# A change to a kernel

A Trainium2 kernel in raw Bass. Each change is traced through the code before it is run; then its result is given, and at the end why.

## The inputs

From the reference program:

~~~python
D_MODEL = 1024
BATCH = 1
SEQ = 1024
DEPTH = 1
HEAD_DIM = 64
BLOCK = 128
WINDOW = 128
A_Q_HEADS = 8
A_KV_HEADS = 2
A_GROUP = A_Q_HEADS // A_KV_HEADS
B_HEADS = 8
N_BRANCHES = 2
ROPE_THETA = 10000.0
RMS_EPS = 1e-6
_ffn_raw = (8 * D_MODEL + 2) // 3
D_FF = ((_ffn_raw + 255) // 256) * 256
A_Q_W = A_Q_HEADS * HEAD_DIM
A_KV_W = A_KV_HEADS * HEAD_DIM
B_W = B_HEADS * HEAD_DIM
GATE_W = N_BRANCHES * D_MODEL
IN_SPLITS = [A_Q_W, A_KV_W, A_KV_W, B_W, B_W, B_W, B_HEADS, GATE_W]
IN_OFFSETS = list(np.cumsum(IN_SPLITS)[:-1])
IN_W = int(sum(IN_SPLITS))
N_ADA = 6
kernel_name = "hybrid_swa_sink_fox_gated_block"
_drawn_inputs = setup_inputs
def setup_inputs(seed: int = 0) -> dict:
    key = jax.random.key(seed)
    ks = jax.random.split(key, 20)
    f32 = jnp.float32
    nrm = lambda k, shape, s: jax.random.normal(k, shape, f32) * s
    x = nrm(ks[0], (BATCH, SEQ, D_MODEL), 1.0)
    c = nrm(ks[1], (BATCH, D_MODEL), 1.0)
    positions = jnp.broadcast_to(jnp.arange(SEQ, dtype=jnp.int32), (BATCH, SEQ))
    w_ada = nrm(ks[2], (DEPTH, D_MODEL, N_ADA * D_MODEL), 0.5 * D_MODEL ** -0.5)
    b_ada = nrm(ks[3], (DEPTH, N_ADA * D_MODEL), 0.01)
    g_pre_mix = 1.0 + nrm(ks[4], (DEPTH, D_MODEL), 0.05)
    g_post_mix = 1.0 + nrm(ks[5], (DEPTH, D_MODEL), 0.05)
    w_in = nrm(ks[6], (DEPTH, D_MODEL, IN_W), D_MODEL ** -0.5)
    b_f = 1.0 + nrm(ks[7], (DEPTH, B_HEADS), 0.1)
    sinks = nrm(ks[8], (DEPTH, A_Q_HEADS), 0.5)
    w_branch_a = nrm(ks[9], (DEPTH, A_Q_W, D_MODEL), A_Q_W ** -0.5)
    w_branch_b = nrm(ks[10], (DEPTH, B_W, D_MODEL), B_W ** -0.5)
    w_out = nrm(ks[11], (DEPTH, D_MODEL, D_MODEL), D_MODEL ** -0.5)
    g_pre_ffn = 1.0 + nrm(ks[12], (DEPTH, D_MODEL), 0.05)
    g_post_ffn = 1.0 + nrm(ks[13], (DEPTH, D_MODEL), 0.05)
    w_ffn_in = nrm(ks[14], (DEPTH, D_MODEL, 2 * D_FF), D_MODEL ** -0.5)
    w_ffn_out = nrm(ks[15], (DEPTH, D_FF, D_MODEL), D_FF ** -0.5)
    return {"x": x, "c": c, "positions": positions, "w_ada": w_ada, "b_ada": b_ada,
            "g_pre_mix": g_pre_mix, "g_post_mix": g_post_mix, "w_in": w_in, "b_f": b_f,
            "sinks": sinks, "w_branch_a": w_branch_a, "w_branch_b": w_branch_b,
            "w_out": w_out, "g_pre_ffn": g_pre_ffn, "g_post_ffn": g_post_ffn,
            "w_ffn_in": w_ffn_in, "w_ffn_out": w_ffn_out}
def setup_inputs(seed=0):
    import zlib
    import numpy as np
    out = dict(_drawn_inputs(seed))
    spreads = {}
    factors = {'b_ada': 3.299, 'b_f': 4.09, 'sinks': 8.0, 'g_post_ffn': 2.702}
    for name, (base, spread) in spreads.items():
        noise = np.random.default_rng([zlib.crc32(name.encode()), seed]).standard_normal(out[name].shape)
        drawn = base * np.exp(spread * noise) if base else spread * noise
        out[name] = __import__('jax').numpy.asarray(drawn.astype(out[name].dtype))
    for name, factor in factors.items():
        out[name] = (out[name] * factor).astype(out[name].dtype)
    return out
~~~

## The kernel

This version passes the check below. Parts that the changes do not touch are left out, as marked.

~~~python
from contextlib import ExitStack
import math
import concourse.bass as bass
from concourse import mybir
F32 = mybir.dt.float32
F32R = mybir.dt.float32r
BF16 = mybir.dt.bfloat16
I32 = mybir.dt.int32
ALU = mybir.AluOpType
ACT = mybir.ActivationFunctionType
P = 128
HALF = 64
NT = 512
# ... lines 14 to 19 left out
BR_BANK = (4, 5, 6, 3)
TERMS = ((0, 0), (0, 1), (1, 0))
def hybrid_layer(nc, x, c, positions, w_ada, b_ada, g_pre_mix, g_post_mix, w_in, b_f, sinks,
                 w_branch_a, w_branch_b, w_out, g_pre_ffn, g_post_ffn, w_ffn_in, w_ffn_out,
                 inv_freq, out):
    S, D = x.shape[1], x.shape[2]
    NTOK = S // P
    KD = D // P
    CH = S // NT
    FT = w_ffn_out.shape[1] // P
    DFF = FT * P
    HD = HALF
    A_Q, A_KV, B_H = sinks.shape[1], 2, b_f.shape[1]
# ... lines 33 to 35 left out
    C_QB = C_VA + A_KV * HD
    C_KB = C_QB + B_H * HD
    C_VB = C_KB + B_H * HD
    C_F = C_VB + B_H * HD
    C_G = C_F + B_H
    VB_W, VA_W = B_H * HD, A_KV * HD
    WV = VB_W + B_H + VA_W
    SM = 1.0 / math.sqrt(HD)
    assert (S, D, HD, VB_W, A_Q, B_H) == (1024, 1024, 64, 512, 8, 8)
    oT_dram = nc.dram_tensor("oT_dram", (8, P, S), F32, kind="Internal").ap()
# ... lines 46 to 48 left out
    KB = 1024
    def at(name, off, shape, dt=F32):
        return nc.alloc_sbuf_tensor_at(name, shape, dt, offset=base + off)
# ... lines 52 to 61 left out
    ones = small("ones", [P, P])
# ... lines 63 to 65 left out
    pcols = small("pcols", [P, 88])
# ... lines 67 to 83 left out
    credit = small("credit", [P, 8])
# ... lines 85 to 92 left out
    R0 = W0 + 24 * KB
    R_SIZE = nc.sbuf_usable_end - base - R0
    assert R_SIZE >= int(128.5 * KB), R_SIZE
    act_hl = [at(f"act_{s}", H0 + i * 32 * KB, [P, KD, S], F32R) for i, s in enumerate(("hi", "lo"))]
    wraw = at("wraw", W0, [P, 2, KD, P])
    w_hl = [at(f"w_{s}", W0 + (1 + i) * 8 * KB, [P, 2, KD, P], F32R) for i, s in enumerate(("hi", "lo"))]
    CS = 72 * KB + 8 * KD * WV
# ... lines 100 to 124 left out
    row_at = [107 * KB, CS + 8 * KB, 104 * KB, 108 * KB, 85 * KB, 79 * KB, 72 * KB, 32 * KB]
    s_row = [at(f"s_row{i}", R0 + o, [P, 2, (i + 1) * P]) for i, o in enumerate(row_at)]
    rope_at = (R0 + CS + 8 * KB, R0 + 100 * KB)
    rope_ab = [[at(f"rope_{s}{n}", o + 2 * i * KB, [P, NT]) for i, s in enumerate("ab")] for n, o in enumerate(rope_at)]
    ostage = [at(f"ostage{i}", R0 + CS + (12 + 2 * i) * KB, [P, NT]) for i in range(2)]
# ... lines 130 to 149 stand in the diff
    SLOTS = 6
    HELD = 3
    w2_at = [R0 + 96 * KB, W0, W0 + 12 * KB, H0, H0 + 12 * KB, H0 + 24 * KB]
    ah_at = [R0 + CS + 8 * KB] + [o + 8 * KB for o in w2_at[1:]]
    w2_hl = [[at(f"w2_{s}{n}", o + 4 * i * KB, [P, D], F32R) for i, s in enumerate(("hi", "lo"))]
# ... lines 155 to 160 left out
    A_T, B_P = 2 * NTOK, 4
    NG = 2 * A_T + B_P * 3 * NTOK
    N_S = A_T + B_P * NTOK
    def step0(pb):
        return 2 * A_T + 3 * NTOK * pb
# ... lines 166 to 170 left out
    o_step = [2 * t + 1 for t in range(A_T)]
# ... lines 172 to 193 left out
    def stored(u):
        return u if u < A_T else A_T + (u - A_T) // 2
    UNIT_PAIR = {0: 0, 2: 1, 3: 2, 4: 3}
    chunks = [(n, ch) for n in range(5) for ch in range(CH)]
# ... lines 198 to 204 stand in the diff
        return 1 if j >= 14 and (j - 14) % 4 == 1 else 7
    def chunk_dst(j):
        n, ch = chunks[j]
        cols = slice(ch * NT, (ch + 1) * NT)
# ... lines 209 to 212 left out
        return [a[:, cols] for a in (kb_hl, qb_hl)[(n - 5) % 2][(n - 5) // 2 % 2]]
    def rope_slot(j):
        return 1 if j >= 2 and j % 2 == 0 else 0
    fills = {8: ([-4], -3), 9: ([-2], -1), 10: (list(range(8)), 11), 11: ([12, 13, 14, 15], 16),
             12: ([17, 18, 19, 20], 21), 13: ([22, 23, 24, 25], 26)}
# ... lines 218 to 223 stand in the diff
        for s, gp in enumerate(steps):
            mm_at[gp].append((j, 3 * KD * s // len(steps), 3 * KD * (s + 1) // len(steps)))
# ... lines 226 to 233 stand in the diff
    N_ADA = 4 * KD
    def h_bank(g):
        return g % 4 if g < 2 * KD else 2 + g % 2
# ... lines 237 to 241 left out
    def free_slot(eng, m):
        half, j = divmod(m - SLOTS, FT)
        if j < FT - HELD:
            eng.wait_ge(slot_used, (FT - HELD) * half + j + 1)
        else:
            eng.wait_ge(z_ready, 4 * half + 4)
# ... lines 248 to 252 left out
    with ExitStack() as ctx:
        PS = ctx.enter_context(nc.psum_tensor("PS", [P, 8, NT], F32))
        def sem(name):
            return ctx.enter_context(nc.semaphore(name))
# ... lines 257 to 259 left out
        ada2_in = [sem("ada2_in0"), sem("ada2_in1")]
        wv_in = [sem(f"wv_in{k}") for k in range(KD)]
        w_in_s = [sem("w_in_s0"), sem("w_in_s1")]
# ... lines 263 to 265 left out
        ada_used, ada_taken, acc_ready = sem("ada_used"), sem("ada_taken"), sem("acc_ready")
        ada_prod = sem("ada_prod")
# ... lines 268 to 275 left out
        w_hi_ok, w_split = sem("w_hi_ok"), sem("w_split")
        proj_ready, proj_hi, proj_taken = sem("proj_ready"), sem("proj_hi"), sem("proj_taken")
        rope_sum, rope_hi, rope_done = sem("rope_sum"), sem("rope_hi"), sem("rope_done")
        s_ready, s_taken, p_ready, norm_ok = sem("s_ready"), sem("s_taken"), sem("p_ready"), sem("norm_ok")
        grp_ready, grp_hi, grp_lo = sem("grp_ready"), sem("grp_hi"), sem("grp_lo")
# ... lines 281 to 287 stand in the diff
        wo_hi_ok, wo_split, m_hi_ok, m_split = sem("wo_hi_ok"), sem("wo_split"), sem("m_hi_ok"), sem("m_split")
        gcol_ok, diag_ok, grow_ready, grow_ok = sem("gcol_ok"), sem("diag_ok"), sem("grow_ready"), sem("grow_ok")
# ... lines 290 to 303 left out
        w_in_v = w_in[0].rearrange("(k p) n -> p k n", p=P)
        w_ada_v = w_ada[0].rearrange("(k p) n -> p k n", p=P)
        w_out_v = w_out[0].rearrange("(k p) n -> k p n", p=P)
        w_a_v = w_branch_a[0].rearrange("(f g d) n -> f d g n", f=2, d=HD)
        w_b_v = w_branch_b[0].rearrange("(k p) n -> p k n", p=P)
# ... lines 309 to 312 left out
        UNIT = 48
        @block.sync
        def _(sp):
# ... lines 316 to 337 left out
            def load_unit(n):
# ... lines 339 to 342 left out
                elif n < 5:
                    for f, col in enumerate((C_QA + UNIT_PAIR[n] * HD, C_QA + (UNIT_PAIR[n] + 4) * HD)):
                        sp.dma_start(wraw[:, n % 2, :, f * HD:(f + 1) * HD],
                                     w_in_v[:, :, col:col + HD]).then_inc(w_in_s[n % 2], 16 + 16 * f)
                else:
                    col = (C_KB, C_QB)[(n - 5) % 2] + (n - 5) // 2 * P
                    sp.dma_start(wraw[:, n % 2], w_in_v[:, :, col:col + P]).then_inc(w_in_s[n % 2], UNIT)
            def load_forget(pb):
                if pb == 0:
                    sp.wait_ge(cum_taken, CH)
                    sp.dma_start(ncum_dram, ncum[:, :]).then_inc(cum_out, 16)
                    sp.wait_ge(cum_out, 16)
                    sp.wait_ge(proj_taken, N_ROPE)
                else:
                    sp.wait_ge(s_taken, A_T + NTOK * pb)
# ... lines 358 to 362 left out
                load_unit(n)
            load_forget(1)
# ... lines 365 to 401 stand in the diff
                sp.wait_ge(x1_ok, t + 1)
                sp.dma_start(x1_dram[t], x1[:, t % 2]).then_inc(x1_out[t % 2], 16)
                if t + 2 < NTOK:
                    sp.dma_start(xr[:, t % 2], x_v[t + 2]).then_inc(xr_in[t % 2], 16)
            with sp.Fori(0, FT - 1) as it:
                for j in range(2):
                    n = N_FF + 2 + j
                    sp.wait_ge(w_split, it * 2 + (n - 1))
                    sp.dma_start(wraw[:, n % 2], w_fi_v[:, :, bass.ds(it * P + (P + j * DFF), P)])\
                        .then_inc(w_in_s[n % 2], UNIT)
            sp.wait_ge(xn_ok, 2 + NTOK)
            for m in range(DOWN):
# ... lines 414 to 416 left out
                if m == 1:
                    sp.wait_ge(ff_ready, 4 * FT)
                    for i in range(2):
                        sp.wait_ge(x1_out[i], 16 * (NTOK // 2))
# ... lines 421 to 433 left out
        def _(pool):
# ... lines 435 to 462 left out
            def split_unit(slot, loads, n, att=False):
                pool.wait_ge(w_in_s[slot], loads)
                if not att:
                    take_wait()
                pool.tensor_copy(w_hl[0][:, slot], wraw[:, slot]).then_inc(w_hi_ok, 1)
                pool.wait_ge(w_hi_ok, n + 1)
# ... lines 469 to 477 stand in the diff
                pool.wait_ge(proj_taken, j + 1)
                pool.tensor_tensor(a[:, :], a[:, :], b[:, :], ALU.add).then_inc(rope_sum, 1)
                pool.wait_ge(rope_sum, j + 1)
                pool.tensor_copy(hi, a[:, :]).then_inc(rope_hi, 1)
                pool.wait_ge(rope_hi, j + 1)
                pool.tensor_tensor(lo, a[:, :], hi.bitcast(F32), ALU.subtract).then_inc(rope_done, 1)
# ... lines 484 to 500 left out
            for gp in range(-4, NG):
                for r in range(N_S):
                    if s_step[r] + 2 == gp:
                        normalise(r)
                for j in evac_at[gp]:
                    if j < N_ROPE:
# ... lines 507 to 526 stand in the diff
                cols = slice(half * NT, (half + 1) * NT)
                pool.wait_ge(h_tmp, g + 1)
                pool.tensor_tensor(act_hl[1][:, k, cols], htmp2[:, g % 2], act_hl[0][:, k, cols].bitcast(F32), ALU.subtract)\
# ... lines 530 to 539 left out
            for m in range(DOWN):
                n = m % SLOTS
                cols = slice(NT * (m // FT), NT * (m // FT) + NT)
                pool.wait_ge(ah_hi_ok, m + 1)
                pool.tensor_tensor(ah_hl[n][1][:, :], act_ff[:, m % FT, cols], ah_hl[n][0][:, :].bitcast(F32),
                                   ALU.subtract).then_inc(ah_split, 1)
# ... lines 546 to 549 left out
        def _(act):
# ... lines 551 to 562 left out
            def h_hi_part(g, scale, shift):
                act.wait_ge(xt_ready, g + 1)
                k, half = g % KD, g // KD % 2
# ... lines 566 to 632 left out
            def out_send(u):
                if u < A_T:
                    a, i = u // NTOK, u % NTOK
                    act.wait_ge(o_taken, u + 1)
                    act.dma_start(oT_dram[2 * a:2 * a + 2, :, i * P:(i + 1) * P].rearrange("l p n -> p l n"),
                                  ostage[u % 2][:, 0:2 * P].rearrange("p (l n) -> p l n", l=2)).then_inc(o_out[u % 2], 16)
                elif u % 2 == 1:
                    st = stored(u)
                    pb, g = (st - A_T) // 2, (st - A_T) % 2
                    act.wait_ge(o_taken, u + 1)
                    act.dma_start(oT_dram[4 + pb, :, g * NT:(g + 1) * NT], ostage[st % 2][:, :]).then_inc(o_out[st % 2], 16)
# ... lines 644 to 647 left out
            for gp in range(-4, NG + 2):
                if 0 <= gp < NG:
                    group_hi(gp)
                for u, at_step in enumerate(o_step):
# ... lines 652 to 658 stand in the diff
                for r in range(N_S):
                    if s_step[r] + 1 == gp:
                        exps(r)
# ... lines 662 to 694 stand in the diff
                for hb in range(2):
                    act.wait_ge(grow_ready, 2 * i + hb + 1)
                    nc.scalar.activation(grow[:, i, hb * NT:(hb + 1) * NT], PS[:, 6 + hb], ACT.Copy).then_inc(grow_ok, 1)
            def y_squares(t):
# ... lines 699 to 702 left out
                else:
                    act.wait_ge(m_split, 2 * KD)
# ... lines 705 to 736 left out
            def down_hi(m):
                n = m % SLOTS
                cols = slice(NT * (m // FT), NT * (m // FT) + NT)
# ... lines 740 to 766 left out
        def _(dve):
            step = [0]
            def link(ins):
# ... lines 770 to 781 stand in the diff
                nc.vector.tensor_scalar(var[:, cols], ssq[:, cols], 1.0 / D, EPS, ALU.mult, ALU.add).then_inc(var_ok, 1)
                dve.wait_ge(rms_ok, half + 1)
                nc.vector.reciprocal(rstd[:, cols], rms[:, cols]).then_inc(rstd_ok, 1)
            dve.wait_ge(bc_in, 64)
            link(nc.vector.tensor_scalar(nsink[:, :], sinkb[:, :], -1.0, None, ALU.mult))
            dve.wait_ge(prow_ready, 1)
            nc.vector.tensor_copy(pcols[:, :], PS[:, 5, 0:88]).then_inc(pcols_ok, 1)
            dve.wait_ge(pcols_ok, 1)
            for j in range(4):
                dve.wait_ge(ada_in[j % 2], 16 * (j // 2 + 1))
                if j >= 2:
                    dve.wait_ge(ada_used, j - 1)
# ... lines 794 to 808 left out
            def h_lo_part(g, scale, shift, tmp):
                k, half = g % KD, g // KD % 2
# ... lines 811 to 814 left out
                cols = slice(half * NT, (half + 1) * NT)
# ... lines 816 to 835 left out
            def rope_products(j):
                bank, ch = chunk_bank(j), chunks[j][1]
                cols = slice(ch * NT, (ch + 1) * NT)
# ... lines 839 to 864 left out
            def score_stat(r):
                is_a, a, i = score_parts(r)
                src = banks(r)
# ... lines 868 to 912 left out
            def out_add(u):
# ... lines 914 to 918 left out
                else:
                    half = slice(0, HALF) if u % 2 == 0 else slice(HALF, P)
# ... lines 921 to 961 left out
            for gp in range(-4, NG + 1):
                if 0 <= gp < NG:
                    group_lo(gp)
                for u, at_step in enumerate(o_step):
                    if at_step + 1 == gp:
                        out_add(u)
# ... lines 968 to 974 stand in the diff
                for r in range(N_S):
                    if s_step[r] + 2 == gp:
                        denominator(r)
# ... lines 978 to 1019 stand in the diff
            nc.vector.tensor_tensor(gm_col[:, KD:2 * KD], adac[:, 5 * KD:6 * KD], pcols[:, 10 * KD:11 * KD], ALU.mult)
            link(nc.vector.scalar_tensor_tensor(out=a_ffn[:, :], in0=adac[:, 4 * KD:5 * KD], scalar=1.0,
                                                in1=pcols[:, 9 * KD:10 * KD], op0=ALU.add, op1=ALU.mult))
# ... lines 1023 to 1030 left out
            def residual(t):
                b = y_bank(t)
                dve.wait_ge(y_sq, t + 1)
                nc.vector.tensor_scalar(var[:, 8 + t:9 + t], ssq[:, 8 + t:9 + t], 1.0 / D, EPS, ALU.mult, ALU.add).then_inc(y_var, 1)
# ... lines 1035 to 1099 left out
        def _(pe):
            def product(out_ap, lhs, rhs, first, last):
                for i, (a, b) in enumerate(TERMS):
                    ins = nc.tensor.matmul(out_ap, lhs[a], rhs[b], start=first and i == 0, stop=last and i == 2)
                return ins
# ... lines 1105 to 1127 left out
            def values(t):
                cols = slice(t * P, (t + 1) * P)
# ... lines 1130 to 1150 left out
            def project(j, first, end):
                n, ch = chunks[j]
                bank = chunk_bank(j)
                if first == 0:
                    pe.wait_ge(w_split, n + 1)
                    if j == 0:
                        pe.wait_ge(h_lo, 2 * KD)
                    elif j in (5, 6):
                        pe.wait_ge(v_taken, 2 * NTOK)
                    elif j == 7:
                        pe.wait_ge(cum_taken, CH)
                    elif 8 <= j < 10:
                        pe.wait_ge(proj_taken, j - 3)
                    elif j == 10:
                        pe.wait_ge(proj_taken, 8)
                    elif j > 10 and chunk_bank(j) == 1:
                        pe.wait_ge(s_taken, A_T + NTOK * ((j - 14) // 4 + 1))
                    elif j > 10:
                        pe.wait_ge(proj_taken, j - 1 if chunk_bank(j - 1) == 1 else j)
                for m in range(first, end):
                    k, (a, b) = m // 3, TERMS[m % 3]
                    ins = nc.tensor.matmul(PS[:, bank], w_hl[a][:, n % 2, k], act_hl[b][:, k, ch * NT:(ch + 1) * NT],
                                           start=(m == 0), stop=(m == 3 * KD - 1))
                if end == 3 * KD:
                    ins.then_inc(proj_ready, 1)
            def cumulate(cc):
                if cc == 0:
                    pe.wait_ge(nlf_ok, 1)
                    pe.wait_ge(v_taken, 2 * NTOK)
# ... lines 1180 to 1249 left out
            def times_v(gp):
# ... lines 1251 to 1260 left out
                if is_a:
                    v = [va_hl[:, max(g - 1, 0) + b, h] for b in range(1 if g == 0 else 2)]
                    c0, m = 2 * P * h, 2 * P
                    first, last = True, True
                else:
                    v = [vb_hl[:, kb, 2 * pb + h]]
                    c0, m = NT - n, n
                    first, last = kb == 0, kb == 4 * g + 3
                for b, vv in enumerate(v):
                    both = vv.rearrange("p a d -> p (a d)")
                    cols = slice(b * m, (b + 1) * m)
# ... lines 1272 to 1286 left out
            for gp in range(-4, NG):
# ... lines 1288 to 1293 left out
                if gp < 0:
                    for r in range(N_S):
                        if s_step[r] == gp:
                            scores(r)
                if 0 <= gp + 1 < NG:
# ... lines 1299 to 1355 stand in the diff
                    pe.wait_ge(diag_ok, r + 1)
                    if r >= 2:
                        pe.wait_ge(grow_ok, r - 1)
                    nc.tensor.matmul(PS[:, 6 + r % 2], ones[:, :], diag[:, :, :].rearrange("p a n -> p (a n)"),
                                     start=True, stop=True).then_inc(grow_ready, 1)
            pe.wait_ge(m_split, 2 * KD)
# ... lines 1362 to 1443 left out
def _inverse_frequencies():
    import numpy as np
    half = np.arange(0, 64, 2, dtype=np.float32) / np.float32(64)
# ... lines 1447 to 1463 left out
~~~

## The check

Each version is built for the chip and then run in the instruction-level simulator with its race detector on. The run must end, and the outputs must be finite and agree with the reference within bounds. A version can fail by a data race, a semaphore race, a deadlock, NaN or inf, wrong values, a read of memory that it has not written, or a refusal by the build. The simulator fills memory that was never written with NaN and refuses most reads of bytes that still belong to an earlier tile. The race detector takes semaphore waits and drains, with what follows from them, as order. Queue order serves between TensorE's matmuls and transposes, except in the row-tile case below; on another engine it does not order a compute instruction's write after an earlier compute instruction's read, whatever the distance. It also counts as data races, when nothing orders them, two engines on one PSUM bank and 32-partition quadrant, reads included; two matmuls from different row tiles of one tiling mode into one bank and quadrant; and two Pool instructions in which different Q7 cores both read or both write the same 16 partitions, the cores being counted from each operand's start partition. A wait on an engine's compute instruction covers its earlier compute instructions. Most reads of SBUF or PSUM bytes last written under another tensor's name are refused, padding included.

## Change 1, to the kernel above

~~~diff
--- before.py
+++ after.py
@@ -130,20 +130,27 @@
     fg = [at(f"fg{i}", R0 + 104 * KB + 256 * i, [P, NTOK, B_H]) for i in range(7)]
     absz, ez, onep, lnp, corr, nlf, pref = fg
     ncum = at("ncum", R0 + 106 * KB, [B_H, S])
-    ob_hl = [at(f"ob_{s}", R0 + 32 * i * KB, [P, KD, S], F32R) for i, s in enumerate(("hi", "lo"))]
-    merged = at("merged", R0 + 64 * KB, [P, KD, S])
-    sg = at("sg", R0 + 96 * KB, [P, 4, NT])
+    oa_raw = at("oa_raw", R0 + 40 * KB, [P, 4, S])
+    oa_hl = [at("oa_hi", R0 + 56 * KB, [P, 4, S], F32R), at("oa_lo", R0 + 40 * KB, [P, 4, S], F32R)]
+    ob_raw = at("ob_raw", R0 + 16 * KB, [P, 4, S])
+    ob_hl = [at("ob_hi", R0, [P, 4, S], F32R), at("ob_lo", R0 + 16 * KB, [P, 4, S], F32R)]
+    merged = at("merged", R0 + 72 * KB, [P, KD, S])
+    sg = at("sg", R0 + CS, [P, 4, NT])
     adaraw = at("adaraw", R0 + CS - 8 * KB, [P, 2, KD, P])
-    ada_acc2 = at("ada_acc2", R0 + CS, [P, 2, P])
+    ACC = 6
+    ada_acc2 = at("ada_acc2", R0 + 32 * KB, [P, ACC, P])
     grow = at("grow", R0 + CS, [P, 2, D])
     woraw = at("woraw", R0 + CS + 8 * KB, [P, 2, D])
-    xr = at("xr", R0 + 64 * KB, [P, 2, D])
+    wo_at = [R0 + (40 + 8 * k) * KB for k in range(4)] + [R0 + 8 * k * KB for k in range(4)]
+    wo_hl = [[at(f"wo_{s}{k}", o + 4 * i * KB, [P, D], F32R) for i, s in enumerate(("hi", "lo"))]
+             for k, o in enumerate(wo_at)]
+    xr = at("xr", R0 + CS + 8 * KB, [P, 2, D])
     x1 = at("x1", R0 + 72 * KB, [P, 2, D])
     xn = at("xn", R0 + 80 * KB, [P, 4, D])
     htmp2 = at("htmp2", R0 + 96 * KB, [P, 2, NT])
     junk2 = at("junk2", R0 + 100 * KB, [P, D])
-    junk_x = at("junk_x", R0 + CS + 8 * KB, [P, D])
-    diag = at("diag", R0 + 96 * KB, [P, 4, P])
+    junk_x = at("junk_x", R0 + CS - 8 * KB, [P, D])
+    diag = at("diag", R0 + 36 * KB, [P, 4, P])
     act_ff = at("act_ff", R0, [P, FT, S])
     sl = at("sl", R0 + CS - 8 * KB, [P, 4, NT])
     w2raw = at("w2raw", R0 + 88 * KB, [P, 2, D])
@@ -198,7 +205,9 @@
     for pb in range(B_P):
         chunks += [(5 + 2 * pb, 0), (6 + 2 * pb, 0), (5 + 2 * pb, 1), (6 + 2 * pb, 1)]
     N_ROPE = 10
-    last_chunk = {n: max(j for j, c in enumerate(chunks) if c[0] == n) for n in range(13)}
+    N_PROJ = len(chunks)
+    chunks += [(13, 0), (13, 1), (14, 0), (14, 1)]
+    last_chunk = {n: max(j for j, c in enumerate(chunks) if c[0] == n) for n in range(15)}
     def chunk_bank(j):
         if j < 10:
             return (0, 1, 2, 3, 4, 5, 6, 7, 4, 5)[j]
@@ -218,6 +227,8 @@
     for pb in range(B_P - 1):
         for nth, (start, steps, gap) in enumerate(((0, 5, 5), (5, 6, 11), (11, 6, 17), (18, 5, 23))):
             fills[14 + 4 * pb + nth] = ([step0(pb) + start + i for i in range(steps)], step0(pb) + gap)
+    for nth, (start, steps, gap) in enumerate(((0, 6, 6), (6, 6, 12), (12, 6, 18), (19, 5, 24))):
+        fills[N_PROJ + nth] = ([step0(B_P - 1) + start + i for i in range(steps)], step0(B_P - 1) + gap)
     mm_at = {gp: [] for gp in range(-4, NG)}
     evac_at = {gp: [] for gp in range(-4, NG + 3)}
     for j, (steps, gap) in fills.items():
@@ -226,8 +237,14 @@
         evac_at[gap].append(j)
     split_at = {gp: [] for gp in range(-4, NG + 3)}
     split_at[5].append(6)
-    for n in range(7, 13):
+    for n in range(7, 16):
         split_at[fills[last_chunk[n - 2]][1]].append(n)
+    oa_step = {step0(B_P - 1) + k: f for f, k in enumerate((7, 9, 11, 14))}
+    ADA_Q = (2, 4, 5, 5, 4, 4, 4, 4)
+    def ada_blocks(q):
+        return range(sum(ADA_Q[:q]), sum(ADA_Q[:q + 1]))
+    def gates_of(q):
+        return 4 * (q - 1)
     N_ATT = 13
     N_BR = 3 * KD
     N_FF = N_ATT + N_BR
@@ -281,7 +298,9 @@
         pv_done, o_half, o_taken, rden_ok = sem("pv_done"), sem("o_half"), sem("o_taken"), sem("rden_ok")
         o_out = [sem(f"o_out{i}") for i in range(2)]
         dve_step, pool_step, act_step = sem("dve_step"), sem("pool_step"), sem("act_step")
+        oa_in, oa_hi_ok, oa_split = sem("oa_in"), sem("oa_hi_ok"), sem("oa_split")
         ob_in, ob_hi_ok, ob_split = sem("ob_in"), sem("ob_hi_ok"), sem("ob_split")
+        wo_early = sem("wo_early")
         g_ready, g_done = sem("g_ready"), sem("g_done")
         br_ready, br_taken, merged_ok = sem("br_ready"), sem("br_taken"), sem("merged_ok")
         wo_in = [sem("wo_in0"), sem("wo_in1")]
@@ -365,37 +384,74 @@
             for n in range(11, 13):
                 load_unit(n)
             load_forget(2)
+            def load_gate_unit(n):
+                q, r = divmod(n - N_ATT, 3)
+                slot, col = n % 2, (q % 4) * 2 * P
+                sp.wait_ge(w_split, n - 1)
+                if r < 2:
+                    c0 = C_G + (q // 4) * D + col + r * P
+                    sp.dma_start(wraw[:, slot], w_in_v[:, :, c0:c0 + P]).then_inc(w_in_s[slot], UNIT)
+                elif q < 4:
+                    for f in range(2):
+                        sp.dma_start(wraw[f * HD:(f + 1) * HD, slot].rearrange("p (g m) n -> p g (m n)", m=2),
+                                     w_a_v[f, :, :, col:col + 2 * P]).then_inc(w_in_s[slot], 16 + 16 * f)
+                else:
+                    sp.dma_start(wraw[:, slot].rearrange("p (g m) n -> p g (m n)", m=2), w_b_v[:, :, col:col + 2 * P])\
+                        .then_inc(w_in_s[slot], UNIT)
+            def load_ada(a):
+                if a >= 2:
+                    sp.wait_ge(acc_ready, 4 + a - 1)
+                c0 = 2 * D + a * P
+                sp.dma_start(adaraw[:, a % 2], w_ada_v[:, :, c0:c0 + P]).then_inc(ada2_in[a % 2], 16)
+            def load_wo(k):
+                if k >= 2:
+                    sp.wait_ge(*((wo_early, k - 1) if k < 6 else (wo_split, k - 5)))
+                sp.dma_start(woraw[:, k % 2], w_out_v[k]).then_inc(wo_in[k % 2], 16)
+            load_gate_unit(13)
+            load_gate_unit(14)
             load_forget(3)
+            sp.wait_ge(s_ready, N_S - NTOK)
+            for i in range(2):
+                sp.wait_ge(o_out[i], 16 * (A_T // 2))
+            for f in range(4):
+                sp.dma_start(oa_raw[:, f], oT_dram[f]).then_inc(oa_in, 16)
+            load_gate_unit(15)
             sp.wait_ge(grp_ready, step0(3) + 8)
-            with sp.Fori(1, KD // 2 + 1) as it:
-                for mm in range(2):
-                    col = it * (2 * P) + (mm - 2) * P
-                    for j in range(3):
-                        n = N_ATT + 3 * mm + j
-                        src = w_in_v[:, :, bass.ds(col + (C_G + j * D), P)] if j < 2 else None
-                        sp.wait_ge(w_split, it * 6 + (n - 1 - 6))
-                        if j < 2:
-                            sp.dma_start(wraw[:, n % 2], src)\
-                                .then_inc(w_in_s[n % 2], UNIT)
-                        else:
-                            for f in range(2):
-                                sp.dma_start(wraw[f * HD:(f + 1) * HD, n % 2, 0:4, :], w_a_v[f, :, :, bass.ds(col, P)])\
-                                    .then_inc(w_in_s[n % 2], 16)
-                            sp.dma_start(wraw[:, n % 2, 4:8, :], w_b_v[:, :, bass.ds(col, P)]).then_inc(w_in_s[n % 2], 16)
-                        for q in ((0,), (1,), (2, 3))[j]:
-                            a = 4 * mm + q
-                            sp.wait_ge(acc_ready, it * 8 + (a + 3 - 8))
-                            sp.dma_start(adaraw[:, a % 2], w_ada_v[:, :, bass.ds(it * (8 * P) + (16 * P + (a - 8) * P), P)])\
-                                .then_inc(ada2_in[a % 2], 16)
-            for k in range(KD):
-                if k >= 2:
-                    sp.wait_ge(wo_split, k - 1)
-                sp.dma_start(woraw[:, k % 2], w_out_v[k]).then_inc(wo_in[k % 2], 16)
+            load_ada(0)
+            load_ada(1)
+            load_gate_unit(16)
+            load_gate_unit(17)
+            sp.wait_ge(pv_done, NG)
+            for i in range(2):
+                sp.wait_ge(o_out[i], 16 * 12)
+            for f in range(4):
+                sp.dma_start(ob_raw[:, f], oT_dram[4 + f]).then_inc(ob_in, 16)
+            for q in range(8):
+                new = [a + 2 for a in ada_blocks(q) if a + 2 < N_ADA]
+                if 0 < q < 7:
+                    load_gate_unit(16 + 3 * q)
+                for a in new[:3]:
+                    load_ada(a)
+                if 0 < q < 7:
+                    load_gate_unit(17 + 3 * q)
+                for a in new[3:]:
+                    load_ada(a)
+                if q < 7:
+                    load_gate_unit(18 + 3 * q)
+                if q == 4:
+                    load_wo(0)
+                    load_wo(1)
+                elif q > 5:
+                    load_wo(q - 4)
+            load_wo(4)
+            load_wo(5)
             for n in (N_FF, N_FF + 1):
                 sp.wait_ge(w_split, n - 1)
                 col = (n - N_FF) * DFF
                 sp.dma_start(wraw[:, n % 2], w_fi_v[:, :, col:col + P]).then_inc(w_in_s[n % 2], UNIT)
-            sp.wait_ge(m_split, 2 * KD)
+            load_wo(6)
+            load_wo(7)
+            sp.wait_ge(wo_split, 4)
             for t in range(2):
                 sp.dma_start(xr[:, t], x_v[t]).then_inc(xr_in[t], 16)
             for t in range(NTOK):
@@ -469,9 +525,19 @@
                 pool.tensor_tensor(w_hl[1][:, slot], wraw[:, slot], w_hl[0][:, slot].bitcast(F32), ALU.subtract)\
                     .then_inc(w_split, 1)
             def split_att(n):
-                if n >= 2:
+                q, r = divmod(n - 2 - N_ATT, 3)
+                if n - 2 in last_chunk:
                     pool.wait_ge(proj_ready, last_chunk[n - 2] + 1)
+                elif n >= 2 and r < 2:
+                    pool.wait_ge(g_ready, gates_of(q) + 2 * r + 2)
+                elif n >= 2:
+                    pool.wait_ge(br_ready, 4 * q + 4)
                 split_unit(n % 2, UNIT * (n // 2 + 1), n, att=True)
+            def split_outputs(f, raw, hl, loaded, hi_ok, split):
+                pool.wait_ge(loaded, 16 * 4)
+                pool.tensor_copy(hl[0][:, f], raw[:, f]).then_inc(hi_ok, 1)
+                pool.wait_ge(hi_ok, f + 1)
+                pool.tensor_tensor(hl[1][:, f], raw[:, f], hl[0][:, f].bitcast(F32), ALU.subtract).then_inc(split, 1)
             def rope_chunk(j):
                 a, b = rope_ab[rope_slot(j)]
                 hi, lo = chunk_dst(j)
@@ -507,20 +573,20 @@
                         rope_chunk(j)
                 for n in split_at[gp]:
                     split_att(n)
-            pool.wait_ge(proj_ready, len(chunks))
-            with pool.Fori(0, KD // 2) as it:
-                for mm in range(2):
-                    for r in range(3):
-                        n = N_ATT + 3 * mm + r
-                        if r == 0:
-                            pool.wait_ge(g_ready, it * 8 + (4 * mm + 4))
-                        elif r == 1:
-                            pool.wait_ge(br_ready, it * 8 + (4 * mm + 4))
-                        else:
-                            pool.wait_ge(g_ready, it * 8 + (4 * mm + 6))
-                        split_unit(n % 2, it * (3 * UNIT) + UNIT * (n // 2 + 1), it * 6 + n)
-            for n, last_use in ((N_FF, g_ready), (N_FF + 1, br_ready)):
-                pool.wait_ge(last_use, 4 + 4 * KD)
+                if gp in oa_step:
+                    pool.wait_ge(s_ready, N_S)
+                    split_outputs(oa_step[gp], oa_raw, oa_hl, oa_in, oa_hi_ok, oa_split)
+            for n in range(16, N_FF):
+                split_att(n)
+                if n in (17, 20, 23, 25):
+                    split_outputs((17, 20, 23, 25).index(n), ob_raw, ob_hl, ob_in, ob_hi_ok, ob_split)
+                if n in (27, 30, 33, 36):
+                    k = (27, 30, 33, 36).index(n)
+                    pool.wait_ge(wo_hi_ok, k + 1)
+                    pool.tensor_tensor(wo_hl[k][1][:, :], woraw[:, k % 2], wo_hl[k][0][:, :].bitcast(F32), ALU.subtract)\
+                        .then_inc(wo_early, 1)
+            for n, last_use, count in ((N_FF, g_ready, gates_of(8)), (N_FF + 1, br_ready, 32)):
+                pool.wait_ge(last_use, count)
                 split_unit(n % 2, UNIT * (n // 2 + 1), n)
             for g in range(2 * KD, 4 * KD):
                 k, half = g % KD, g // KD % 2
@@ -652,7 +718,11 @@
                     if at_step + 1 == gp:
                         out_half(u)
                 for j in evac_at[gp]:
-                    if j >= N_ROPE:
+                    if j >= N_PROJ:
+                        act.wait_ge(proj_ready, j + 1)
+                        act.wait_ge(s_taken, N_S)
+                        nc.scalar.activation(sg[:, j - N_PROJ], PS[:, chunk_bank(j)], ACT.Sigmoid).then_inc(g_done, 1)
+                    elif j >= N_ROPE:
                         act.wait_ge(proj_ready, j + 1)
                         act.wait_ge(s_ready, (8, 16, 24, 32)[(j - N_ROPE) // 4])
                         nc.scalar.activation(chunk_dst(j)[0], PS[:, chunk_bank(j)], ACT.Copy).then_inc(proj_hi, 1)
@@ -662,33 +732,33 @@
                 for u, at_step in enumerate(o_step):
                     if at_step + 2 == gp:
                         out_send(u)
-            act.wait_ge(pv_done, NG)
-            for i in range(2):
-                act.wait_ge(o_out[i], 16 * 12)
-            for p in range(8):
-                act.dma_start(merged[:, p, :], oT_dram[p]).then_inc(ob_in, 16)
-            def gate(m4, m2, j):
-                act.wait_ge(g_ready, m4 + (j + 5))
-                act.wait_ge(merged_ok, m2 + (j % 2 + 1))
+            def gate(q, j):
+                act.wait_ge(g_ready, gates_of(q) + j + 1)
+                act.wait_ge(*((br_taken, 4 * (q - 1) + j + 1) if q < 5 else (merged_ok, 4 * (q - 5) + j + 1)))
                 nc.scalar.activation(sg[:, j], PS[:, j], ACT.Sigmoid).then_inc(g_done, 1)
-            def outputs_hi(p):
-                nc.scalar.activation(ob_hl[0][:, p], merged[:, p], ACT.Copy).then_inc(ob_hi_ok, 1)
-            act.wait_ge(ob_in, 16 * 8)
-            for p in range(8):
-                outputs_hi(p)
-            with act.Fori(0, KD // 2) as it:
-                for mm in range(2):
-                    for j in range(4):
-                        gate(it * 8 + 4 * mm, it * 4 + 2 * mm, j)
+            def wo_hi(k):
+                act.wait_ge(wo_in[k % 2], 16 * (k // 2 + 1))
+                nc.scalar.activation(wo_hl[k][0][:, :], woraw[:, k % 2], ACT.Copy).then_inc(wo_hi_ok, 1)
             def merged_hi(k, half):
                 cols = slice(half * NT, (half + 1) * NT)
+                act.wait_ge(merged_ok, 2 * k + half + 1)
                 nc.scalar.activation(act_hl[0][:, k, cols], merged[:, k, cols], ACT.Copy).then_inc(m_hi_ok, 1)
-            act.wait_ge(br_ready, 4 + 4 * KD)
-            act.wait_ge(merged_ok, 2 + 2 * KD)
-            for k in range(KD):
-                act.wait_ge(wo_in[k % 2], 16 * (k // 2 + 1))
-                nc.scalar.activation(ob_hl[0][:, k], woraw[:, k % 2], ACT.Copy).then_inc(wo_hi_ok, 1)
+            for q in range(1, 8):
+                for j in range(4):
+                    gate(q, j)
+                if q == 4:
+                    act.wait_ge(br_ready, 16)
+                if q >= 4:
+                    wo_hi(q - 4)
+            for k in range(6):
                 merged_hi(k, 0)
+            act.wait_ge(br_ready, 32)
+            wo_hi(4)
+            merged_hi(6, 0)
+            wo_hi(5)
+            merged_hi(7, 0)
+            wo_hi(6)
+            wo_hi(7)
             for k in range(KD):
                 merged_hi(k, 1)
             for i in range(2):
@@ -770,12 +840,7 @@
                 step[0] += 1
                 ins.then_inc(dve_step, 1)
                 dve.wait_ge(dve_step, step[0])
-            nc.vector.memset(credit[:, 0:1], 0.0).then_inc(merged_ok, 2)
             nc.vector.memset(credit[:, 1:2], 0.0).then_inc(ff_ok, 4)
-            nc.vector.memset(credit[:, 2:3], 0.0).then_inc(br_taken, 4)
-            nc.vector.memset(credit[:, 5:6], 0.0).then_inc(g_ready, 4)
-            nc.vector.memset(credit[:, 6:7], 0.0).then_inc(br_ready, 4)
-            nc.vector.memset(credit[:, 7:8], 0.0).then_inc(g_done, 4)
             def norm_rows(half):
                 cols = slice(4 * half, 4 * half + 4)
                 dve.wait_ge(ssq_ok, 4 * half + 4)
@@ -968,7 +1033,7 @@
                 for j in evac_at[gp]:
                     if j < N_ROPE:
                         rope_products(j)
-                    else:
+                    elif j < N_PROJ:
                         dve.wait_ge(proj_hi, j - N_ROPE + 1)
                         hi, lo = chunk_dst(j)
                         nc.vector.tensor_tensor(lo, PS[:, chunk_bank(j)], hi.bitcast(F32), ALU.subtract).then_inc(proj_taken, 1)
@@ -978,42 +1043,53 @@
                 for r in range(N_S):
                     if s_step[r] == gp:
                         score_stat(r)
-            for p in range(8):
-                dve.wait_ge(ob_hi_ok, p + 1)
-                nc.vector.tensor_tensor(ob_hl[1][:, p], merged[:, p], ob_hl[0][:, p].bitcast(F32), ALU.subtract)\
-                    .then_inc(ob_split, 1)
-            with dve.Fori(0, KD // 2) as it:
-                for mm in range(2):
-                    for j in range(4):
-                        a = 4 * mm + j
-                        dve.wait_ge(ada2_in[a % 2], it * 64 + 16 * (a // 2 + 1))
-                        nc.vector.tensor_tensor(adaraw[:, a % 2], adaraw[:, a % 2],
-                                                pcols[:, 0:KD].unsqueeze(2).broadcast_to([P, KD, P]), ALU.mult)\
-                            .then_inc(ada_prod, 1)
-                        dve.wait_ge(ada_prod, it * 8 + (a + 1))
-                        dve.wait_ge(ada_used, it * 8 + (a + 3))
-                        nc.vector.tensor_reduce(out=ada_acc2[:, a % 2], in_=adaraw[:, a % 2].rearrange("p k n -> p n k"),
-                                                op=ALU.add, axis=mybir.AxisListType.X).then_inc(acc_ready, 1)
-                    for j in range(4):
-                        dve.wait_ge(g_done, it * 8 + (4 * mm + j + 5))
-                        dve.wait_ge(br_ready, it * 8 + (4 * mm + j + 5))
-                        nc.vector.tensor_tensor(sg[:, j], PS[:, BR_BANK[j]], sg[:, j], ALU.mult).then_inc(br_taken, 1)
-                    for ch in range(CH):
-                        dve.wait_ge(br_taken, it * 8 + (4 * mm + ch + 7))
-                        nc.vector.tensor_tensor(merged[:, bass.ds(it * 2 + mm, 1), ch * NT:(ch + 1) * NT]
-                                                .rearrange("p a n -> p (a n)"), sg[:, ch], sg[:, 2 + ch], ALU.add)\
-                            .then_inc(merged_ok, 1)
+            def ada_block(a):
+                dve.wait_ge(ada2_in[a % 2], 16 * (a // 2 + 1))
+                nc.vector.tensor_tensor(adaraw[:, a % 2], adaraw[:, a % 2],
+                                        pcols[:, 0:KD].unsqueeze(2).broadcast_to([P, KD, P]), ALU.mult).then_inc(ada_prod, 1)
+                dve.wait_ge(ada_prod, a + 1)
+                if a >= ACC:
+                    dve.wait_ge(ada_used, 4 + a - ACC + 1)
+                nc.vector.tensor_reduce(out=ada_acc2[:, a % ACC], in_=adaraw[:, a % 2].rearrange("p k n -> p n k"),
+                                        op=ALU.add, axis=mybir.AxisListType.X).then_inc(acc_ready, 1)
+            def branch_out(q, j):
+                k, cols = 2 * (q % 4) + j // 2, slice((j % 2) * NT, (j % 2 + 1) * NT)
+                dve.wait_ge(g_done, 4 * q + j + 1)
+                dve.wait_ge(br_ready, 4 * q + j + 1)
+                if q < 4:
+                    nc.vector.tensor_tensor(merged[:, k, cols], PS[:, BR_BANK[j]], sg[:, j], ALU.mult).then_inc(br_taken, 1)
+                else:
+                    nc.vector.tensor_tensor(sg[:, j], PS[:, BR_BANK[j]], sg[:, j], ALU.mult).then_inc(br_taken, 1)
+                    dve.wait_ge(br_taken, 4 * q + j + 1)
+                    nc.vector.tensor_tensor(merged[:, k, cols], merged[:, k, cols], sg[:, j], ALU.add).then_inc(merged_ok, 1)
             def merged_lo(k, half):
                 cols = slice(half * NT, (half + 1) * NT)
                 dve.wait_ge(m_hi_ok, half * KD + k + 1)
                 nc.vector.tensor_tensor(act_hl[1][:, k, cols], merged[:, k, cols], act_hl[0][:, k, cols].bitcast(F32),
                                         ALU.subtract).then_inc(m_split, 1)
-            dve.wait_ge(merged_ok, 2 + 2 * KD)
-            for k in range(KD):
+            def wo_lo(k):
                 dve.wait_ge(wo_hi_ok, k + 1)
-                nc.vector.tensor_tensor(ob_hl[1][:, k], woraw[:, k % 2], ob_hl[0][:, k].bitcast(F32), ALU.subtract)\
+                nc.vector.tensor_tensor(wo_hl[k][1][:, :], woraw[:, k % 2], wo_hl[k][0][:, :].bitcast(F32), ALU.subtract)\
                     .then_inc(wo_split, 1)
-                merged_lo(k, 0)
+            for j in range(4):
+                branch_out(0, j)
+            for q in range(8):
+                for a in ada_blocks(q):
+                    ada_block(a)
+                if q == 7:
+                    for k in range(4):
+                        merged_lo(k, 0)
+                if q > 0:
+                    for j in range(4):
+                        branch_out(q, j)
+            wo_lo(4)
+            merged_lo(4, 0)
+            merged_lo(5, 0)
+            wo_lo(5)
+            merged_lo(6, 0)
+            wo_lo(6)
+            merged_lo(7, 0)
+            wo_lo(7)
             dve.wait_ge(ada_used, 4 + N_ADA)
             link(nc.vector.tensor_tensor(adac[:, 2 * KD:6 * KD], PS[:, 7, 0:N_ADA], pcols[:, 3 * KD:7 * KD], ALU.add))
             nc.vector.tensor_tensor(gm_col[:, 0:KD], adac[:, 2 * KD:3 * KD], pcols[:, 8 * KD:9 * KD], ALU.mult)
@@ -1299,57 +1375,59 @@
                     transpose_p(gp + 1)
                 if gp >= 0:
                     times_v(gp)
-            pe.wait_ge(proj_taken, len(chunks))
-            pe.wait_ge(s_taken, N_S)
-            pe.wait_ge(o_taken, len(o_step))
-            pe.wait_ge(grp_lo, NG)
-            with pe.Fori(0, KD // 2) as it:
-                for mm in range(2):
-                    for r in range(3):
-                        n = N_ATT + 3 * mm + r
-                        pe.wait_ge(w_split, it * 6 + (n + 1))
-                        if r < 2:
-                            for ch in range(CH):
-                                j = 2 * r + ch
-                                if j < 3:
-                                    pe.wait_ge(g_done, it * 8 + (4 * mm + j + 1))
-                                else:
-                                    pe.wait_ge(br_taken, it * 8 + (4 * mm + 4))
-                                for k in range(KD):
-                                    ins = product(PS[:, j], [w[:, n % 2, k] for w in w_hl],
-                                                  [a[:, k, ch * NT:(ch + 1) * NT] for a in act_hl], k == 0, k == KD - 1)
-                                ins.then_inc(g_ready, 1)
-                        else:
-                            pe.wait_ge(ob_split, 8)
-                            for j in range(4):
-                                ch = j % 2
-                                if j < 3:
-                                    pe.wait_ge(br_taken, it * 8 + (4 * mm + j + 1))
-                                else:
-                                    pe.wait_ge(g_done, it * 8 + (4 * mm + 8))
-                                for kk in range(4):
-                                    k = 4 * (j // 2) + kk
-                                    ins = product(PS[:, BR_BANK[j]], [w[:, n % 2, k] for w in w_hl],
-                                                  [a[:, k, ch * NT:(ch + 1) * NT] for a in ob_hl], kk == 0, kk == 3)
-                                ins.then_inc(br_ready, 1)
-                        for q in ((), (0, 1), (2, 3))[r]:
-                            a = 4 * mm + q
-                            pe.wait_ge(acc_ready, it * 8 + (a + 5))
-                            nc.tensor.matmul(PS[:, 7, bass.ds(it * 8 + a, 1)], ada_acc2[:, a % 2], ones[:, 0:1],
-                                             start=True, stop=True).then_inc(ada_used, 1)
+            def gates(q):
+                for j in range(4):
+                    n, ch = N_ATT + 3 * q + j // 2, j % 2
+                    pe.wait_ge(w_split, n + 1)
+                    pe.wait_ge(*((g_done, gates_of(q) + j + 1) if j < 3 else (br_taken, 4 * q)))
+                    for k in range(KD):
+                        ins = product(PS[:, j], [w[:, n % 2, k] for w in w_hl],
+                                      [a[:, k, ch * NT:(ch + 1) * NT] for a in act_hl], k == 0, k == KD - 1)
+                    ins.then_inc(g_ready, 1)
+            def branch(q):
+                n = N_ATT + 3 * q + 2
+                pe.wait_ge(w_split, n + 1)
+                pe.wait_ge(oa_split if q < 4 else ob_split, 4)
+                if q == 0:
+                    pe.wait_ge(proj_taken, N_PROJ)
+                    pe.wait_ge(s_taken, N_S)
+                    pe.wait_ge(o_taken, len(o_step))
+                    pe.wait_ge(grp_lo, NG)
+                for j in range(4):
+                    if j == 3:
+                        pe.wait_ge(g_done, 4 * q + 4)
+                    elif q > 0:
+                        pe.wait_ge(br_taken, 4 * (q - 1) + j + 1)
+                    for kk in range(4):
+                        ins = product(PS[:, BR_BANK[j]], [w[:, n % 2, 2 * kk + j // 2] for w in w_hl],
+                                      [o[:, kk, (j % 2) * NT:(j % 2 + 1) * NT] for o in (oa_hl if q < 4 else ob_hl)],
+                                      kk == 0, kk == 3)
+                    ins.then_inc(br_ready, 1)
+            def ada_sum(a):
+                pe.wait_ge(acc_ready, 4 + a + 1)
+                nc.tensor.matmul(PS[:, 7, a:a + 1], ada_acc2[:, a % ACC], ones[:, 0:1], start=True, stop=True)\
+                    .then_inc(ada_used, 1)
+            for q in range(8):
+                if q > 0:
+                    gates(q)
+                branch(q)
+                if q > 0:
+                    for a in (*(ada_blocks(0) if q == 1 else ()), *ada_blocks(q)):
+                        ada_sum(a)
             def out_proj(t, k):
                 b = y_bank(t)
                 for hb in range(2):
                     ins = product(PS[:, b + hb], [a[:, k, t * P:(t + 1) * P] for a in act_hl],
-                                  [w[:, k, hb * NT:(hb + 1) * NT] for w in ob_hl], k == 0, k == KD - 1)
+                                  [w[:, hb * NT:(hb + 1) * NT] for w in wo_hl[k]], k == 0, k == KD - 1)
                 if k == KD - 1:
                     ins.then_inc(y_ready, 1)
-            pe.wait_ge(g_done, 4 + 4 * KD)
-            pe.wait_ge(br_taken, 4 + 4 * KD)
+            pe.wait_ge(g_done, 32)
             for k in range(KD):
-                pe.wait_ge(wo_split, k + 1)
+                pe.wait_ge(*((wo_early, k + 1) if k < 4 else (wo_split, k - 3)))
                 pe.wait_ge(m_split, k + 1)
-                for t in range(3):
+                for t in (0, 2, 1):
+                    if k == 0 and t > 0:
+                        pe.wait_ge(br_taken, 30 if t == 2 else 32)
                     out_proj(t, k)
                 if k >= 4:
                     r = k - 4
~~~

### Trace

1. The diff, hunk by hunk.
- Layout: `oa_raw`/`oa_lo` at R0+40 KB, `oa_hi` at 56 KB, `ob_hi` at 0, `ob_raw`/`ob_lo` at 16 KB, `merged` at 72 KB, `sg` at CS, `ada_acc2` (6 slots) at 32 KB. `wo_hl` lies over oa and ob; `xr`, `junk_x` and `diag` move.
- Chunks: `N_PROJ = len(chunks)`, then four gate chunks (units 13, 14) are appended, with `fills`, `split_at`, `oa_step`, `ADA_Q`.
- New semaphores `oa_in`, `oa_hi_ok`, `oa_split`, `wo_early`.
- SP: gate loads, oa/ob loads, ada and wo loads are unrolled.
- Pool: `split_att` extended, `split_outputs`, early wo lows.
- ACT: evacuates gate chunks with a sigmoid; gate, wo and merged highs are unrolled.
- DVE: credits removed, gate chunks skipped, `branch_out` and `ada_block` unrolled.
- PE: `gates`, `branch`, `ada_sum`; the out-projection reads `wo_hl`. `project` is not in any hunk.

2. Space. WV = 512 + 8 + 128 = 648, so CS = 72 KB + 8·8·648 B = 72 + 40.5 = 112.5 KB. `sg` is 4·512·4 = 8 KB, ending at 120.5 KB. `woraw` and `xr` are 8 KB at 120.5, ending at 128.5 KB = 131584 B. The assertion asks for exactly `int(128.5 * KB)` = 131584 B, so the top is unchanged and fits. `ada_acc2` ends at 35 KB, `diag` takes 36 to 38 KB, `merged` 72 to 104 KB, `adaraw` 104.5 to 112.5 KB. None of these overlap where they are live together.

3. Does `oa_raw` land on live attention data? SP waits `s_ready, N_S - NTOK` and `o_out[i]` at 16·8, and Pool waits `s_ready, N_S` before writing `oa_hi`. The addresses of the B keys and queries are in lines left out, so the match between those waits and the tenants cannot be completed. The printed waits at least make pair 2's scores complete before the load and pair 3's before the high part.

4. SP loads at the start of the new section. `load_gate_unit(13)` waits `w_split` 12, meaning units 0..11 are split; slot 1 was last read by unit 11's split. Unit 14 waits 13. Unit 15 (r = 2, q = 0) waits 14 and posts 16 + 32 = 48 = UNIT, as `split_att` expects. The view `(g m) n -> g (m n)` gives [64, 4, 256] against a source [64, 4, 256]. These waits agree.

5. Split steps. Unit 13 is split at the gap of chunk 24, unit 14 at that of chunk 25 (both in pair 2), unit 15 at the gap of chunk 27. So both gate units have their weights before pair 3's chunks start, and `pe.wait_ge(w_split, n + 1)` with n = 13, 14 (14 and 15) can be met.

6. Chunk numbers. Five rope units times two give 0..9; four pairs times four give 10..25. So `N_PROJ = 26`, and the gate chunks are j = 26, 27, 28, 29 = (13,0), (13,1), (14,0), (14,1). Their fills begin at step0(3)+0, +6, +12 and +19, with evacuation at +6, +12, +18 and +24.

7. Banks. `return 1 if j >= 14 and (j - 14) % 4 == 1 else 7`: j = 26 gives 12 % 4 = 0, bank 7; j = 27 gives 1, bank 1; j = 28 and 29 give 2 and 3, bank 7. Thus j = 28 reuses the bank that the sigmoid of j = 26 reads.

8. What does PE wait for before each? `project` is unchanged, so with `first == 0`:
- j = 26: last branch, `chunk_bank(25)` is 7, wait `proj_taken` 26. Chunk 25 is taken by DVE; met.
- j = 27: bank 1, wait `s_taken` at A_T + NTOK·((27−14)//4 + 1) = A_T + 4·NTOK = N_S. The same rule stands at +5 in earlier pairs, and scores need no more than this pair's inputs; it closes.
- j = 28: last branch, `chunk_bank(27)` is 1, so the wait is `proj_taken` ≥ j − 1 = 27.
- j = 29: `chunk_bank(28)` is 7, so the wait is `proj_taken` ≥ 29.

9. Can `proj_taken` reach 27? For j of 10..25 DVE posts one: `... ALU.subtract).then_inc(proj_taken, 1)`. The branch is now `elif j < N_PROJ`, so DVE does nothing for 26..29. ACT's new branch for `j >= N_PROJ` ends in `ACT.Sigmoid).then_inc(g_done, 1)` and never touches `proj_taken`. For j below 10 the increment sits in the left-out body of `rope_products`.

10. Could the rope chunks give more than one each? Pool's `pool.wait_ge(proj_taken, j + 1)` counts one per chunk, SP's `proj_taken, N_ROPE` takes ten as all of them, and the bank-7 rule for j = 11 needs exactly 11 for chunk 10 to be the one taken. The new `branch(0)` also waits `proj_taken, N_PROJ`, that is 26, as the complete count. So the total is 10 + 16 = 26, one short of 27.

11. Does PE really reach j = 28? `mm_at` is built from every entry of `fills`, and ACT's `act.wait_ge(proj_ready, j + 1)` expects all four gate chunks to be projected in the attention loop. PE's queue therefore stops at step0(3)+12, in the middle of pair 3. No later instruction on DVE or ACT raises `proj_taken`, so the wait is never met. ACT then waits for `proj_ready` 29 at +18, and DVE and Pool wait for PE's later groups; SP stops at `pv_done, NG`.

12. Remaining places, briefly. `ADA_Q` sums to 2+4+5+5+4·4 = 32 = N_ADA. `load_ada(a)` waits `acc_ready` 4 + a − 1, which covers the reduce of block a−2. `merged_ok` reaches 16, and `merged_hi` waits 2k + half + 1, matching the order q = 4 + k//2. `wo_split` counts only k = 4..7, and SP's `wo_split, 4` matches that. `split_att(17)` waits `br_ready` 4, the last use of unit 15; `split_att(18)` waits `g_ready` 2, the last use of unit 16. `wo_hi(0)` follows `br_ready, 16`, after the last oa product, and `wo_hi(4)` follows `br_ready, 32`. The removed credits match the new zero-based counts: `br_ready`, `br_taken` and `g_done` all start at 4·q + j + 1 with q = 0.

13. Weighing. Steps 8 to 10 give a wait that no increment can meet, on every schedule. Unseen addresses in step 3 could hide an earlier race or a stale read, but no printed line shows one. The first failure to expect is that PE never passes the wait of chunk 28, so the run should stop in a deadlock.

Verdict before the run: it deadlocks (chance of passing: 3 in 100).

### Result

The version deadlocked.

~~~text
DeadlockException: Deadlock detected!
simulate(): machine quiescent with 25 timeline(s) still parked — deadlock:
  core 0 I-2318: parked on SemWait { wait: SyncWait { sync_type: semaphore, id: 162, ant_name: Some("grp_ready"), wait_mode: sem_ge_imm, wait_value: Some(118), wait_reg: None }, receive_overhead_ns: 4 }
  core 0 I-315: parked on SemWait { wait: SyncWait { sync_type: semaphore, id: 165, ant_name: Some("pv_done"), wait_mode: sem_ge_imm, wait_value: Some(128), wait_reg: None }, receive_overhead_ns: 0 }
  core 0 I-3999: parked on SemWait { wait: SyncWait { sync_type: semaphore, id: 163, ant_name: Some("grp_hi"), wait_mode: sem_ge_imm, wait_value: Some(118), wait_reg: None }, receive_overhead_ns: 7 }
[cut]
~~~

## Trying a fix

Steps 8 to 10 found it: chunk 28 waits for `proj_taken` 27 while the total is 26. `step0(3)` + 12 is 116, where PE stops, so `grp_ready` and `grp_hi` never reach 118 and SP's `pv_done` 128 is unmet. Chunk 29's wait for 29 fails likewise. The message is cut.

~~~diff
--- before.py
+++ after.py
@@ -1242,4 +1242,6 @@
                     elif j > 10 and chunk_bank(j) == 1:
                         pe.wait_ge(s_taken, A_T + NTOK * ((j - 14) // 4 + 1))
+                    elif j > N_PROJ:
+                        pe.wait_ge(g_done, j - N_PROJ - (1 if chunk_bank(j - 1) == 1 else 0))
                     elif j > 10:
                         pe.wait_ge(proj_taken, j - 1 if chunk_bank(j - 1) == 1 else j)
~~~

Chunk 28 now waits for `g_done` 1, the sigmoid of chunk 26 in bank 7, and chunk 29 for 3, that of chunk 28. ACT posts these at +6 and +18, before PE asks at +12 and +19. Chunk 26 keeps `proj_taken` 26 and chunk 27 keeps `s_taken`. The counts of the later section agree. What remains is the risk that the deadlock hid a race or stale read at addresses in left-out lines. Chance of passing: 82 in 100.

The patched version deadlocked.

~~~text
DeadlockException: Deadlock detected!
simulate(): machine quiescent with 8 timeline(s) still parked — deadlock:
  Core 0: SP waits for PL, PL waits for ACT, ACT waits for SP.
  The program has branches, so an instruction said to be still to come may never run.
  Core 0: SP is stuck at I-388 (DMACopy, kernel.py:399): w_split (Sem151) is 28 and must be >= 29. PL I-1076 (TensorTensor, kernel.py:525) would add 1, but comes 3 instructions after I-1071, where PL is stuck; 14 more instructions would add to it.
  Core 0: PL is stuck at I-1071 (TensorTensor, kernel.py:586): wo_hi_ok (Sem188) is 0 and must be >= 1. ACT I-2414 (Activation, kernel.py:741) would add 1, but ACT is stuck at it; 7 more instructions would add to it.
[cut]
~~~

### A second try, on top of the first

The first fault is gone: PE passed chunks 28 and 29, and a deadlock that they hid now shows in the same change. The 28 in `w_split` means units 0 to 27 are split. SP at q = 4 is in `load_gate_unit(30)`, whose wait is n − 1 = 29. Pool, past unit 27, needs `wo_hi_ok` 1 before it splits unit 28. ACT's `wo_hi(0)` needs `wo_in[0]`, but `load_wo(0)` is queued behind unit 30. The message is cut, yet it names this ring. At q = 6 the slip returns: unit 36 needs `w_split` 35, Pool holds at 34 for `wo_hi_ok` 3, and `load_wo(2)` stands behind unit 36. With Pool's early lows left where they are, the repair in SP's queue must issue both rows' loads before the third gate unit. Moving that block keeps the early lows and every count.

~~~diff
--- before.py
+++ after.py
@@ -437,6 +437,4 @@
                 for a in new[3:]:
                     load_ada(a)
-                if q < 7:
-                    load_gate_unit(18 + 3 * q)
                 if q == 4:
                     load_wo(0)
@@ -444,4 +442,6 @@
                 elif q > 5:
                     load_wo(q - 4)
+                if q < 7:
+                    load_gate_unit(18 + 3 * q)
             load_wo(4)
             load_wo(5)
~~~

At q = 4 SP reaches `load_wo(0)` after unit 29, which needs only `w_split` 28. At q = 6 `load_wo(2)` follows unit 35, which needs 34, and its `wo_early` 1 is already posted. `load_wo(3)` needs `wo_early` 2, and units 37 and 38 need 36 and 37; all can be met. The new risk is `woraw` being written earlier, though `pv_done` and `o_out` already stand before it. Races in left-out tenants remain possible. Chance of passing: 80 in 100.

The patched version passed the check.

The pass confirms both mends together and cures the two deadlocks. Nothing of the change is given up; unit 30 and unit 36 are only loaded after the rows. The q = 6 half was not tested alone, and the patched version was not run on a chip. The first forecast named a hidden race or stale read as what remained, but a deadlock remained. "must issue both rows' loads" is too strong: row 1 is first needed after unit 30.

## Why change 1 failed

A wait above the total of its semaphore's increments never ends; the rule comes from the code. Before the change the list held 26 chunks, so the last wait in this branch asked for 25 and could be met.

The second rule is that an in-order queue must not hold a load behind a wait which needs that load. In the older kernel the row loads and their splits came after all gate units. A chip would hang too; the Trainium skill's page on debugging hangs lists unsatisfiable semaphore waits among the causes.

The trace in hindsight. The trace's verdict was right, and steps 8 to 10 decided it. Step 11 is false in "ACT then waits for `proj_ready` 29 at +18": ACT's `group_hi` for step 117, which is +13, comes first, so ACT likely parks on its wait for that group. The same step is likely false of Pool too: chunk 27 could start only with all scores taken, so Pool likely has no group left to wait for in its loop and runs on to `split_att(16)`, which waits for `proj_ready` 30.

Step 12 checked `wo_split` but never traced `wo_early` against SP's load order, so it missed the second deadlock. Step 8's closing of chunk 27 rested on left-out lines; the stop at +12, past that chunk's start at +6, fits it. Step 3's doubt about the `oa_raw` bytes is settled for the simulator, since the patched version keeps those addresses and passed.

To carry over. When new items join a list whose producer waits on a running count of evacuations, recount that semaphore's total if their evacuation posts another one. When one engine's in-order loads feed another's waits, trace both queues together for a cycle.
